# A change to a kernel

A Trainium2 kernel in raw Bass. Each change is traced through the code before it is run; then its result is given, and at the end why.

## The inputs

From the reference program:

~~~python
D_MODEL = 1024
BATCH = 1
SEQ = 256
DEPTH = 2
DEC_BATCH = 1
DEC_SEQ = 1024
PAST_LEN = 256
GRID_W = 64
N_EVEN = (DEPTH + 1) // 2
N_ODD = DEPTH // 2
A_WIDTH = D_MODEL // 2
A_GROUPS = 4
A_GROUP_DIM = A_WIDTH // A_GROUPS
CHUNK = 128
B_HEADS = 4
B_DK = (D_MODEL // 2) // B_HEADS
B_DV = (D_MODEL // 2) // B_HEADS
RET_CHUNK = 128
ROPE_BASE = 10000.0
ROPE_PAIRS_AXIS = B_DK // 4
POOL_WINDOWS = (2, 4, 8, 16)
POOL_GROUPS = len(POOL_WINDOWS)
POOL_DIM = D_MODEL // POOL_GROUPS
D_FF = 4 * D_MODEL
EPS = 1e-6
QK_W = B_HEADS * B_DK
V_W = B_HEADS * B_DV
IN_SPLITS = (A_WIDTH, 2 * A_WIDTH, 2 * A_WIDTH + QK_W, 2 * A_WIDTH + 2 * QK_W,
             2 * A_WIDTH + 2 * QK_W + V_W, 2 * A_WIDTH + 2 * QK_W + 2 * V_W)
IN_WIDTH = 2 * A_WIDTH + 2 * QK_W + 3 * V_W
OUT_WIDTH = A_WIDTH + V_W
kernel_name = "hybrid_gmlp_retention_pool_diffusion_step"
_drawn_inputs = setup_inputs
def setup_inputs(seed: int = 0) -> dict:
    key = jax.random.key(seed)
    ks = jax.random.split(key, 24)
    f32 = jnp.float32
    nrm = lambda k, shape, s: jax.random.normal(k, shape, f32) * s
    gammas = 1.0 - 2.0 ** (-5.0 - jnp.arange(B_HEADS, dtype=f32))
    decay_base = jnp.log(-jnp.log(gammas))
    return {
        "x_prompt": nrm(ks[0], (BATCH, SEQ, D_MODEL), 1.0),
        "x_sample": nrm(ks[1], (DEC_BATCH, DEC_SEQ, D_MODEL), 1.0),
        "state_ret": nrm(ks[2], (DEC_BATCH, N_EVEN, 2, B_HEADS, B_DK, B_DV), 0.5),
        "c": nrm(ks[3], (DEC_BATCH, D_MODEL), 1.0),
        "c_ctx": nrm(ks[4], (D_MODEL,), 1.0),
        "ada_w": nrm(ks[5], (DEPTH, D_MODEL, 6 * D_MODEL), 0.5 * D_MODEL ** -0.5),
        "ada_b": nrm(ks[6], (DEPTH, 6 * D_MODEL), 0.01),
        "norm_mix": 1.0 + nrm(ks[7], (DEPTH, D_MODEL), 0.05),
        "norm_mlp": 1.0 + nrm(ks[8], (DEPTH, D_MODEL), 0.05),
        "mlp_w1": nrm(ks[9], (DEPTH, D_MODEL, D_FF), D_MODEL ** -0.5),
        "mlp_w2": nrm(ks[10], (DEPTH, D_FF, D_MODEL), D_FF ** -0.5),
        "ev_w_in": nrm(ks[11], (N_EVEN, D_MODEL, IN_WIDTH), D_MODEL ** -0.5),
        "ev_w_s": nrm(ks[12], (N_EVEN, A_GROUPS, CHUNK, CHUNK), CHUNK ** -0.5),
        "ev_b_s": 1.0 + nrm(ks[13], (N_EVEN, A_GROUPS, CHUNK), 0.1),
        "ev_vnorm": 1.0 + nrm(ks[14], (N_EVEN, A_GROUPS, A_GROUP_DIM), 0.05),
        "ev_decay": decay_base[None, None, :] + nrm(ks[15], (N_EVEN, 2, B_HEADS), 0.1),
        "ev_w_out": nrm(ks[16], (N_EVEN, OUT_WIDTH, D_MODEL), OUT_WIDTH ** -0.5),
        "od_w_pool": nrm(ks[17], (N_ODD, POOL_GROUPS, POOL_DIM, POOL_DIM), POOL_DIM ** -0.5),
        "od_pool_scale": 1.0 + nrm(ks[18], (N_ODD, D_MODEL), 0.1),
        "final_norm": 1.0 + nrm(ks[19], (D_MODEL,), 0.05),
    }
def setup_inputs(seed=0):
    import zlib
    import numpy as np
    out = dict(_drawn_inputs(seed))
    spreads = {}
    factors = {'ev_b_s': 3.946,
     'ev_vnorm': 7.988,
     'state_ret': 2.749,
     'norm_mlp': 2.959,
     'od_pool_scale': 3.259}
    for name, (base, spread) in spreads.items():
        noise = np.random.default_rng([zlib.crc32(name.encode()), seed]).standard_normal(out[name].shape)
        drawn = base * np.exp(spread * noise) if base else spread * noise
        out[name] = __import__('jax').numpy.asarray(drawn.astype(out[name].dtype))
    for name, factor in factors.items():
        out[name] = (out[name] * factor).astype(out[name].dtype)
    return out
~~~

## The kernel

This version passes the check below. Parts that the changes do not touch are left out, as marked.

~~~python
import numpy as np
import concourse.bass as bass
from concourse import mybir
F32 = mybir.dt.float32
F32R = mybir.dt.float32r
ALU = mybir.AluOpType
ACT = mybir.ActivationFunctionType
P = 128
D = 1024
DT = D // P
SAMPLE, PROMPT = 1024, 256
T = SAMPLE + PROMPT
# ... lines 13 to 16 left out
F = 4096
UC = 256
NCH = F // UC
# ... lines 20 to 37 left out
U_MLP = [U_OUT + N_OUT, U_OUT + N_OUT + 2 * NCH + 1]
U_ONE = U_MLP[1]
# ... lines 40 to 42 left out
ADA_BATCH = NMOD // NCH
# ... lines 44 to 48 left out
ADA_OUT_AT = {1: (0, 0), 2: (0, 1), 3: (0, 2), 4: (0, 3), 7: (1, 0), 8: (1, 1), 9: (1, 2), 10: (1, 3),
# ... lines 50 to 79 left out
FAST = [range(1, NCH - 1), range(0)]
HD = DT // 2
FACTORS = {1: ("A11", "B11"), 2: ("A12", "B21"), 3: ("S4", "B22"), 4: ("A22", "T4"), 5: ("S1", "T1"), 6: ("S2", "T2"),
           7: ("S3", "T3")}
# ... lines 84 to 91 left out
LO_ORDER = ["B11", "B21", "T1", "T2", "B22", "T3", "T4", "p0", "p1"]
# ... lines 93 to 95 left out
def products(l, ch):
    if not isinstance(ch, int):
        return FAST_GRP * ch + (GRP - FAST_GRP) if len(FAST[l]) else GRP * ch
    return GRP * ch + (FAST_GRP - GRP) * sum(1 for c in FAST[l] if c < ch)
def halves(l, ch):
    if not isinstance(ch, int):
# ... lines 102 to 110 left out
def advances_before(s):
    return sum(1 for a in ADVANCE if a < s)
PLAIN = 2
NSUP = NCH // 2
Q_PASS = 4 * (NCH - PLAIN)
F_PASS = 4 * HD
W_PASS = U_ONE + NCH
M_AT = {"1": 1, "2": 2, "5": 3, "6": 4, "p0": 5, "7": 6, "p1": 7, "4": 8, "3": 9}
A_AT = {"u1": 1, "u5": 2, "u2": 3, "p0r": 4, "p0": 5, "p1r": 6, "p1": 7, "B21r": 8, "B21": 9}
D_AT = {"s11": 1, "B11": 2, "s22": 3, "B22": 4, "s12": 5, "B12": 6, "T1": 7, "T3": 8, "T2": 9, "T4": 10}
PIECES = ("B11", "B21", "p", "T2", "T1", "T3", "B22", "T4")
Q = {name: i for i, name in enumerate(PIECES)}
PLAIN_BLOCKS = (END_BLOCKS, (1, 0, 2))
PLAIN_NAME = {(0, 0): "B11", (1, 0): "B21", (0, 1): "B12", (1, 1): "B22", (0, 2): "p0", (1, 2): "p1"}
SEQ2 = ("1", "2", "pa", "pb", "6", "5", "7", "3", "4")
PER2 = HD * len(SEQ2)
SECOND_W = {"1": "A11", "2": "A12", "6": "S2", "5": "S1", "7": "S3", "3": "S4", "4": "A22"}
SECOND_M = {"1": "B11", "2": "B21", "6": "T2", "5": "T1", "7": "T3", "3": "B22", "4": "T4"}
SECOND_TO = {"1": (0, 0), "2": (0, 0), "pa": (2, 0), "pb": (2, HD), "6": (1, 0), "5": (1, HD), "7": (1, HD), "3": (1, 0),
             "4": (0, HD)}
SAME_BANK = {"1": ("4", 1), "2": ("3", 1), "pa": ("2", 0), "pb": ("pa", 0), "6": ("1", 0), "5": ("pb", 0), "7": ("6", 0),
             "3": ("5", 0), "4": ("7", 0)}
SAME_TILE = {"1": ("2", 1), "2": ("1", 0), "pa": ("pa", 1), "pb": ("pb", 1), "6": ("3", 1), "5": ("7", 1), "7": ("5", 0),
# ... lines 134 to 140 stand in the diff
M2_END = PER2 * (NSUP - 1)
LAST_BANK = (4, 5, 2, 3)
YT_KB = (48, 52, 56, 60, 72, 76, 32, 36, 16, 20)
def first_mm(ch):
    return 6 * ch if isinstance(ch, int) and ch < PLAIN else 9 * ch - 3 * PLAIN
def first_act(ch):
    return 12 * ch if isinstance(ch, int) and ch < PLAIN else 9 * ch + 3 * PLAIN
def first_dve(ch):
# ... lines 149 to 154 stand in the diff
def after(eng, sem, n):
    if isinstance(n, int) and n <= 0:
        return
    eng.wait_ge(sem, n)
def build(nc, ctx, x_prompt, x_sample, state_ret, c, c_ctx, ada_w, ada_b, norm_mix, norm_mlp, mlp_w1, mlp_w2,
          ev_w_in, ev_w_s, ev_b_s, ev_vnorm, ev_decay, ev_w_out, od_w_pool, od_pool_scale, final_norm,
          small_const, pos_const, rope_const, y_prompt, y_sample, new_state):
    KB = 1024
    base = (nc.sbuf_base + 31) // 32 * 32
    def at(name, kb, shape, dt=F32):
        return nc.alloc_sbuf_tensor_at(name, shape, dt, offset=base + int(kb * KB))
    A_H, A_L, A_X, A_M, A_E, A_R0, A_R1, A_ST, A_AD, A_V, A_C = 0, 40, 80, 120, 140, 160, 176, 192, 200, 204, 217
    hH = at("hH", A_H, [P, DT, T], F32R)
    hL = at("hL", A_L, [P, DT, T], F32R)
    X = at("X", A_X, [P, DT, T])
    midH = at("midH", A_M, [P, HT, T], F32R)
    midL = at("midL", A_M + 10, [P, HT, T], F32R)
    ringH = [at(f"ringH{i}", a, [P, 2048], F32R) for i, a in enumerate((A_R0, A_R1))]
    ringL = [at(f"ringL{i}", a + 8, [P, 2048], F32R) for i, a in enumerate((A_R0, A_R1))]
    stage = at("stage", A_ST, [P, 2048])
    hs_b = [at(f"hs{i}", A_E + 4 + 2 * i, [P, 512]) for i in range(2)]
    sq_b = [at("sq0", A_E + 13, [P, 512]), at("sq1", A_V + 11, [P, 512])]
    xtok = at("xtok", A_H, [P, NT, D])
# ... lines 178 to 258 left out
    O_KB = {"p": 0, "B11": 2, "B22": 4, "T1": 6, "T2": 8, "T3": 10, "B21": 12, "T4": 14}
    out1 = {name: at(f"mid{name}", A_E + 4 + kb, [P, 512]) for name, kb in O_KB.items()}
    u1, u5, out1["B12"], s4 = (at(name, A_AD + 2 * i, [P, 512]) for i, name in enumerate(("u1", "u5", "u2", "s4")))
    u2 = out1["B12"]
    full00, full01, full11 = (at(name, kb, [P, HD, 512]) for name, kb in (("full00", A_M + 8), ("full01", A_M + 16), ("full11", A_M)))
    SUM_KB = ((A_H + 16, A_L + 16), (A_M + 8, A_M + 16))
    qsH = [at(f"qsH{c}", a, [P, 4, 512], F32R) for c, (a, _) in enumerate(SUM_KB)]
    qsL = [at(f"qsL{c}", b, [P, 4, 512], F32R) for c, (_, b) in enumerate(SUM_KB)]
    qsF = [at(f"qsF{c}", b, [P, 4, 512]) for c, (_, b) in enumerate(SUM_KB)]
    F_KB = {"B11": 0, "p": 8, "B21": 40, "T2": 48, "T1": 24, "T3": 32, "B22": 64, "T4": 72}
# ... lines 269 to 276 left out
    S = [[at("SF0", A_AD, [P, HEADS, P]), at("SF1", A_AD + 2, [P, HEADS, P])],
         [at("SB0", A_M + 18, [P, HEADS, P]), at("SB1", A_V + 8, [P, HEADS, P])]]
# ... lines 279 to 306 left out
    w_raw, w_hi, w_lo, a_raw, a_acc, a_mm = sem("w_raw"), sem("w_hi"), sem("w_lo"), sem("a_raw"), sem("a_acc"), sem("a_mm")
# ... lines 308 to 334 left out
    m_mm, m_act, m_dve = sem("m_mm"), sem("m_act"), sem("m_dve")
    q_add, q_hi, q_lo = sem("q_add"), sem("q_hi"), sem("q_lo")
# ... lines 337 to 374 left out
    def h_part(q, part, d, tb):
        if q == 3:
            return (h1H, h1L)[part][tb][:, d, :]
        return (hH, hL)[part][:, d, cols(tb)]
    MID_PART = {"B11": (0, 0), "B21": (1, 0), "T1": (0, 1), "B22": (1, 1), "T2": (0, 0), "T3": (1, 0), "p0": (0, 2), "p1": (1, 2)}
    def hidden(name):
        if name == "T4":
# ... lines 382 to 384 left out
    def weight(l, name, d):
        if name[0] == "S":
            i = int(name[1]) - 1
            return tuple(m[:, i, d * P:(d + 1) * P] for m in (sumH, sumL))
        k, n0 = int(name[2]) - 1, HD * (int(name[1]) - 1)
        return tuple(r[(U_MLP[l] + 1) % 2][:, k * D + (n0 + d) * P:k * D + (n0 + d + 1) * P] for r in (ringH, ringL))
    def mid_at(s, name, c=None):
        if c is None:
            return m_dram[bass.ds(s, 1), Q[name]].rearrange("s p c n -> (s p) c n")
        return m_dram[bass.ds(s, 1), Q[name], :, c, :].rearrange("s p n -> (s p) n")
    def first_weight(slot, name, k):
        if name[0] == "S":
            i = int(name[1]) - 1
            return tuple(m[:, i, k * P:(k + 1) * P] for m in (qsH[0], qsL[0]))
        f, kk = int(name[1]) - 1, HD * (int(name[2]) - 1) + k
        return tuple(r[slot][:, kk * UC + f * P:kk * UC + (f + 1) * P] for r in (ringH, ringL))
    def quarter(raw, name):
        f, k0 = int(name[1]) - 1, HD * (int(name[2]) - 1)
        return raw[:, :].rearrange("p (k n) -> p k n", k=DT)[:, k0:k0 + HD, f * P:(f + 1) * P]
    def second_weight(c, name, d):
        if name[0] == "S":
            i = int(name[1]) - 1
            return tuple(m[:, i, d * P:(d + 1) * P] for m in (qsH[c], qsL[c]))
        k, n0 = int(name[2]) - 1, HD * (int(name[1]) - 1)
        return tuple(r[(U_ONE + c) % 2][:, k * D + (n0 + d) * P:k * D + (n0 + d + 1) * P] for r in (ringH, ringL))
    def rows_of(m, i):
        return m[:, :].rearrange("p (k n) -> p k n", k=HT)[:, :, 512 * i:512 * (i + 1)]
    def slot_free(U):
        if U < 2:
            return (ada0_mm, 8)
        if U <= U_OUT + 1:
            return (in_mm, IN_CUM[U - 1])
        if U <= U_MLP[0] + 1:
            return (out_mm, NTB * HT * (U - 2 - U_OUT + 1))
        if U == U_POOL:
            return (m1_mm[0], NTB * HT * NCH)
        if U == U_POOL + 1:
            return (m2_mm[0], products(0, NCH))
        return (pool_mm, GRP)
    block = ctx.enter_context(nc.Block())
    @block.sync
    def _(sp):
        def raw(U, view, split=DT):
            after(sp, w_lo, U)
            sp.dma_start(stage[:, :].rearrange("p (k n) -> p k n", k=split), view).then_inc(w_raw, 16)
        def raw_static(U):
            if U < U_OUT:
                raw(U, win_v[:, :, IN_UNITS[U][2]:IN_UNITS[U][2] + UC])
            elif U < U_MLP[0]:
                raw(U, wout_v[:, :, (U - U_OUT) * UC:(U - U_OUT + 1) * UC])
# ... lines 435 to 527 left out
        for k in range(2, NT):
            state_loads(k)
            gate_loads(k)
            part, g = (hH, hL)[k % 2], (k - 2) // 2
            sp.dma_start(part[:, g, :].bitcast(F32), a_dram[k % 2][:, g, :]).then_inc(a_back, 16)
# ... lines 533 to 551 left out
        with sp.Fori(1, NCH - 1) as ch:
            mlp0_loads(ch, lambda: raw_mlp(0, ch + 1, 0), lambda: raw_mlp(0, ch + 1, 1))
        mlp0_loads(NCH - 1, lambda: raw_static(U_POOL), lambda: raw_static(U_MLP[1]))
# ... lines 555 to 557 left out
        def w1_load(ch):
            sp.wait_ge(w_lo, U_ONE + ch)
            sp.wait_ge(q_add, 4 * ch - 8)
# ... lines 561 to 566 left out
        def plain_stores(ch):
            a0, names = first_act(ch), [PLAIN_NAME[(f, tb)] for tb in PLAIN_BLOCKS[ch] for f in range(HT)]
            for g, name in enumerate(names):
                if name in ("B11", "B21", "B22", "p1"):
                    sp.wait_ge(m_act, a0 + 2 * (g + 1))
                    mid_store(0, ch, name[0] if name == "p1" else name, name[0] if name == "p1" else name)
                if ch == 1 and name == "B21":
                    w1_load(3)
            for i, name in enumerate(("T1", "T3", "T2", "T4")):
                sp.wait_ge(m_dve, first_dve(ch) + i + 1)
                mid_store(0, ch, name, name)
        def first_stores(s, c):
            ch = 2 * s + c
            sp.wait_ge(m_dve, first_dve(ch) + D_AT["B11"])
            mid_store(s, c, "B11", "B11")
            sp.wait_ge(m_dve, first_dve(ch) + D_AT["B22"])
            mid_store(s, c, "B22", "B22")
            if not isinstance(s, int):
                w1_load(ch + 2)
            elif c == 0:
                sp.wait_ge(w_lo, U_ONE + NCH)
                sp.wait_ge(q_add, 4 * (NCH - PLAIN))
# ... lines 589 to 591 left out
            sp.wait_ge(m_act, first_act(ch) + A_AT["B21"])
            mid_store(s, c, "B21", "B21")
            if isinstance(s, int):
                sp.wait_ge(m_dve, first_dve(ch) + D_AT["B12"])
                mid_store(s, c, "T1", "B12")
            else:
                for name in ("T1", "T3", "T2", "T4"):
# ... lines 599 to 610 left out
        last = NCH - 1
        sp.wait_ge(m_mm, first_mm(last) + M_AT["1"])
        for name in PIECES:
            sp.wait_ge(*out_done(name, 2))
        mid_load(0, "B11")
        mid_load(0, "B21")
        sp.wait_ge(m_mm, first_mm(last) + M_AT["2"])
        mid_load(0, "p")
        mid_load(0, "T2")
        for p, ds, signal in (("5", slice(0, 3), x_kept), ("6", slice(3, 4), x_kept), ("7", slice(4, 6), x_again),
                              ("7", slice(6, 8), x_again)):
            sp.wait_ge(m_mm, first_mm(last) + M_AT[p])
# ... lines 623 to 627 left out
        sp.wait_ge(m_mm, first_mm(last) + M_AT["3"])
        for name in ("T1", "T3", "B22", "T4"):
            mid_load(0, name)
        for name in PIECES:
            sp.wait_ge(*out_done(name, (NCH if name in ("B11", "B21", "B22", "p", "T1") else NCH - 2)))
        def second_loads(s, plain=False):
            sp.wait_ge(m2_mm[1], at2(s, "1", 3))
            mid_load(s + 1, "B11")
            sp.wait_ge(m2_mm[1], at2(s, "2", 3))
            mid_load(s + 1, "B21")
            sp.wait_ge(w_lo, W_PASS + 4 * s + 4)
            sp.wait_ge(q_add, Q_PASS + 8 * s + 8)
            w2_load(s + 1, 0)
            w2_load(s + 1, 1)
            for p, name in (("pb", "p"), ("6", "T2"), ("5", "T1"), ("7", "T3"), ("3", "B22"), ("4", "T4")):
                if plain and name in ("T2", "T3", "T4"):
# ... lines 644 to 657 left out
    def _(act):
        def split_hi(U, free, slot):
            act.wait_ge(w_raw, 16 * (U + 1))
            act.wait_ge(*free)
            nc.scalar.activation(ringH[slot][:, :], stage[:, :], ACT.Copy).then_inc(w_hi, 1)
# ... lines 663 to 678 left out
        def split_hi_half(U, half):
# ... lines 680 to 682 left out
            e = nc.scalar.activation(ringH[U % 2][:, hs], stage[:, hs], ACT.Copy)
            if half == 1:
                e.then_inc(w_hi, 1)
        def apply_hi(tb):
            act.wait_ge(gain_ok, 1)
            for d in range(DT):
# ... lines 689 to 692 left out
                nc.scalar.activation(hH[:, d, cols(tb)], hs_b[i % 2][:, 0:TB[tb][1]], ACT.Copy).then_inc(h_hi, 1)
# ... lines 694 to 718 left out
        for b in range(4):
            act.wait_ge(ada0_mm, 2 * (b + 1))
            nc.scalar.activation(mod_rows[0:2, 512 * b:512 * (b + 1)], bank[b][0:2, :], ACT.Copy).then_inc(row_ok, 1)
            if b == 1:
                act.wait_ge(w_raw, 16)
                nc.scalar.activation(ringH[0][:, :], stage[:, :], ACT.Copy).then_inc(w_hi, 1)
        def swap_halves(hd):
            after(act, rot_ok, hd - 1)
            unit = [(k, h) for k, h, _, _ in IN_UNITS].index(("qk"[hd // HEADS], hd % HEADS // HT))
# ... lines 728 to 731 left out
        for ui, (kind, half, _, tok) in enumerate(IN_UNITS):
            for g in range(IN_GROUPS[ui]):
# ... lines 734 to 746 left out
                if tok:
# ... lines 748 to 751 left out
                    elif kind == "val":
# ... lines 753 to 755 left out
                        ev = nc.scalar.activation(val[:, g, lo:hi], src, ACT.Copy)
# ... lines 757 to 761 left out
                else:
# ... lines 763 to 771 left out
                    else:
# ... lines 773 to 775 left out
                        ev = nc.scalar.activation(qk[:, hd, cols(tb)], src, ACT.Copy,
# ... lines 777 to 796 left out
        for k in range(NT + 3):
            m = k - 3
            if 0 <= m < NT:
                act.wait_ge(bt_mm, m + 1)
                nc.scalar.activation(hH[:, HEADS:DT, m * P:(m + 1) * P],
                                     bank[6 + m % 2][:, :].rearrange("p (h i) -> p h i", h=HEADS), ACT.Copy).then_inc(b_hi, 1)
# ... lines 803 to 837 left out
        def pool_tile_hi(j):
            c = STAT[2]
            act.wait_ge(t_rs, j + 1)
            nc.scalar.activation(tH[END_TILES[j]][:, :], tile_pair(2, j)[:, :], ACT.Copy, scale=ysum[:, j, c + 2:c + 3]).then_inc(t_hi, 1)
        def pooled_hi(n):
            nth, g = UNITS[n]
            w, cond = TB[END_BLOCKS[nth]][1:]
            for f in range(HT):
# ... lines 846 to 852 left out
                nc.scalar.activation(pH[:, n % 2, f, 0:w], pF[:, f, 0:w], ACT.Copy).then_inc(p_hi, 1)
# ... lines 854 to 862 left out
        for d in range(DT):
            norm_hi(1, 1, d)
            if d in (2, 3, 5, 6):
                tile_square(1, (2, 3, 5, 6).index(d) + 6)
        tile_sd(1, 2)
        def mlp(l, ch, first=False, last=False):
# ... lines 869 to 871 left out
            def hidden_hi(g):
# ... lines 873 to 876 left out
                act_ = nc.scalar.activation(midH[:, g % HT, cols(tb)], r_b[g % 3][:, 0:TB[tb][1]], ACT.Copy)
# ... lines 878 to 903 left out
        def mlp_fast(l, ch):
# ... lines 905 to 913 left out
            def high(name, src=None):
                hi, _, full = hidden(name)
                nc.scalar.activation(hi, full if src is None else src, ACT.Copy).then_inc(mid_hi[l], 1)
            split_hi(U + 1, (m2_mm[l], products(l, ch)), (U_MLP[l] + 1) % 2)
            act.wait_ge(s_add[l], 4 * ch)
            nc.scalar.activation(sumH[:, :, :], sumF[:, :, :], ACT.Copy).then_inc(s_hi[l], 1)
            relu(0, r_b[0][:, :])
            act.wait_ge(sqr_ok[l], n0 + 1)
            high("B11", r_b[0][:, :])
            relu(1, r_b[1][:, :])
            act.wait_ge(sqr_ok[l], n0 + 2)
            high("B21", r_b[1][:, :])
            relu(2, r_b[2][:, :])
            act.wait_ge(t_full[l], 4 * ch - 3)
            high("T1")
            relu(3, hidden("B22")[2])
            square(3, hidden("B22")[2])
            act.wait_ge(t_full[l], 4 * ch - 2)
            high("T2")
            act.wait_ge(sqr_ok[l], n0 + 4)
            high("B22")
# ... lines 935 to 937 left out
            high("T3")
            high("T4")
# ... lines 940 to 947 left out
        with act.Fori(1, NCH - 1) as ch:
            mlp_fast(0, ch)
        mlp(0, NCH - 1, last=True)
# ... lines 951 to 979 left out
        for d in range(DT):
            norm_hi(3, 1, d)
            if d in (2, 3, 5, 6):
                tile_square(3, (2, 3, 5, 6).index(d) + 6)
        tile_sd(3, 2)
        def plain_group(ch, g):
# ... lines 986 to 988 left out
            act.wait_ge(m_mm, first_mm(ch) + g + 1)
            if ch > 0:
                if name == "B12":
                    act.wait_ge(m_dve, first_dve(ch - 1) + 2)
                else:
                    act.wait_ge(*out_done("p" if tb == 2 else name, ch))
                    act.wait_ge(m_dve, first_dve(ch - 1) + {"B11": 1, "B22": 3, "B21": 4}.get(name, 1))
            nc.scalar.activation(dst, bank[g][:, 0:w], ACT.Relu).then_inc(m_act, 1)
            act.wait_ge(m_act, first_act(ch) + 2 * g + 1)
            nc.scalar.activation(dst, dst, ACT.Square).then_inc(m_act, 1)
        def quarter_hi(i):
            g = G_ORDER[i]
            for k in range(HD):
                act.wait_ge(g_full, HD * G_FULL[g] + k + 1)
                nc.scalar.activation(gH[g][:, k, :], gF[g][:, k, :], ACT.Copy).then_inc(g_hi, 1)
        def sum1_hi(ch, i):
            act.wait_ge(q_add, 4 * ch - 8 + i)
            nc.scalar.activation(qsH[0][:, i - 1, :], s4[:, :] if i == 4 else qsF[0][:, i - 1, :], ACT.Copy).then_inc(q_hi, 1)
        def copied(dst, src):
            nc.scalar.activation(dst[:, :], src[:, :], ACT.Copy).then_inc(m_act, 1)
        def relu_squared(dst, src, at):
            nc.scalar.activation(dst, src, ACT.Relu).then_inc(m_act, 1)
            act.wait_ge(m_act, at)
            nc.scalar.activation(dst, dst, ACT.Square).then_inc(m_act, 1)
        def w2_high(s, c, part):
            act.wait_ge(w2_raw[c], 16 * NT + 16 * s + 16)
            nc.scalar.activation(rows_of(ringH[(U_ONE + c) % 2], part), rows_of(stages[c], part), ACT.Copy).then_inc(w_hi, 1)
# ... lines 1016 to 1024 stand in the diff
            m0, a0, d0, end = first_mm(ch), first_act(ch), first_dve(ch), isinstance(s, int) and c == 1
            act.wait_ge(m_mm, m0)
            sum1_hi(ch, 4)
            act.wait_ge(m_mm, m0 + M_AT["1"])
            act.wait_ge(m_dve, first_dve(ch - 1) + D_AT["s22"])
# ... lines 1030 to 1035 stand in the diff
            act.wait_ge(m_dve, first_dve(ch - 1) + D_AT["B22"])
            copied(u5, bank[2])
            act.wait_ge(m_mm, m0 + M_AT["6"])
            if isinstance(s, int) and c == 1:
                act.wait_ge(*out_done("T1", ch))
            act.wait_ge(m_dve, d0 if isinstance(s, int) and c == 1 else d0 - 2)
            copied(u2, bank[2 - 2])
            act.wait_ge(m_mm, m0 + M_AT["p0"])
            act.wait_ge(*out_done("p", ch))
            relu_squared(out1["p"][:, 0:UC], bank[3][:, 0:UC], a0 + A_AT["p0r"])
# ... lines 1046 to 1057 stand in the diff
            relu_squared(out1["B21"][:, :], bank[0][:, :], a0 + A_AT["B21r"])
        def second_pass(s, plain=False):
            act.wait_ge(m2_mm[1], PER2 * s) if not isinstance(s, int) or s > 0 else act.wait_ge(m_mm, first_mm(NCH - 1) + 9)
            if not isinstance(s, int) or s > 0:
                w2_high(s, 0, 1)
                w2_high(s, 1, 1)
            mid_high(s, "B22")
            mid_high(s, "T4")
            act.wait_ge(m2_mm[1], at2(s, "pa", 3))
            w2_high(s + 1, 0, 0)
            w2_high(s + 1, 1, 0)
            mid_high(s + 1, "B11")
            mid_high(s + 1, "B21")
            mid_high(s + 1, "p")
            if plain:
                mid_high(s + 1, "T1")
                return
            mid_high(s + 1, "T2")
            sum2_hi(s + 1, 1)
            sum2_hi(s + 1, 2)
            mid_high(s + 1, "T1")
            sum2_hi(s + 1, 3)
            mid_high(s + 1, "T3")
            sum2_hi(s + 1, 4)
        split_hi(U_ONE + 1, slot_free(U_ONE + 1), (U_ONE + 1) % 2)
        plain_group(0, 0)
        plain_group(0, 1)
        for d in range(DT):
            norm_hi(3, 2, d)
        for g in range(2, 6):
            plain_group(0, g)
        split_hi(U_ONE + 2, (m_mm, first_mm(1)), U_ONE % 2)
        quarter_hi(0)
        plain_group(1, 0)
        quarter_hi(1)
# ... lines 1093 to 1119 stand in the diff
        with act.Fori(1, NSUP - 2) as s:
            second_pass(s)
        second_pass(NSUP - 2, plain=True)
        act.wait_ge(m2_mm[1], M2_END)
        w2_high(NSUP - 1, 0, 1)
        w2_high(NSUP - 1, 1, 1)
        mid_high(NSUP - 1, "B22")
        for j in range(NT):
            act.wait_ge(yt_mm, j + 1)
            nc.scalar.activation(sq_end[:, :], pair[END_PAIR[j]][:, :], ACT.Square, accum_out=ysum[:, j, 0:1]).then_inc(yt_sum, 1)
            act.wait_ge(yt_sum, j + 1)
            nc.scalar.activation(ysum[:, j, 1:2], ysum[:, j, 0:1], ACT.Sqrt, bias=eps_t[:, :], scale=1.0 / D).then_inc(yt_sd, 1)
    @block.gpsimd
    def _(pool):
        def split_lo(U, slot=None):
            slot = U % 2 if slot is None else slot
            pool.wait_ge(w_hi, U + 1)
            nc.gpsimd.tensor_tensor(ringL[slot][:, :], stage[:, :], ringH[slot][:, :].bitcast(F32),
                                    ALU.subtract).then_inc(w_lo, 1)
        def add_square(i):
            t, d = BY_BLOCK[i]
            if d == 0:
                return
# ... lines 1143 to 1249 left out
        def mlp_fast(l, ch):
            U = U_MLP[l] + 2 * ch
            a11, a21, a12, a22 = (stage[:, 512 * i:512 * (i + 1)] for i in range(4))
            s1, s2, s3, s4 = (sumF[:, i, :] for i in range(4))
# ... lines 1254 to 1260 left out
            nc.gpsimd.tensor_tensor(s4, a12, s2, ALU.subtract).then_inc(s_add[l], 1)
# ... lines 1262 to 1268 left out
        with pool.Fori(1, NCH - 1) as ch:
            mlp_fast(0, ch)
        mlp(0, NCH - 1, last=True)
# ... lines 1272 to 1281 left out
        def sum1_lo(ch, i):
            pool.wait_ge(q_hi, 4 * ch - 8 + i)
            nc.gpsimd.tensor_tensor(qsL[0][:, i - 1, :], s4[:, :] if i == 4 else qsF[0][:, i - 1, :],
                                    qsH[0][:, i - 1, :].bitcast(F32), ALU.subtract).then_inc(q_lo, 1)
        def next_sums(ch, c, m0=None):
            a11, a21, a12, a22 = (quarter(stage, name) for name in ("A11", "A21", "A12", "A22"))
            f1, f2, f3 = (qsF[0][:, i, :].rearrange("p (k n) -> p k n", k=HD) for i in range(3))
            f4 = s4[:, :].rearrange("p (k n) -> p k n", k=HD)
            q0 = 4 * ch - 8
            pool.wait_ge(w_raw, 16 * (U_ONE + ch + 1))
            if m0 is not None:
                pool.wait_ge(m_mm, m0 + M_AT["5"])
            nc.gpsimd.tensor_tensor(f1, a21, a22, ALU.add).then_inc(q_add, 1)
            if m0 is not None:
                pool.wait_ge(m_mm, m0 + M_AT["6"])
            pool.wait_ge(q_add, q0 + 1)
            nc.gpsimd.tensor_tensor(f2, f1, a11, ALU.subtract).then_inc(q_add, 1)
            split_lo(U_ONE + ch, (U_ONE + c) % 2)
            if m0 is not None:
                pool.wait_ge(m_mm, m0 + M_AT["7"])
            nc.gpsimd.tensor_tensor(f3, a11, a21, ALU.subtract).then_inc(q_add, 1)
            pool.wait_ge(q_add, q0 + 2)
            nc.gpsimd.tensor_tensor(f4, a12, f2, ALU.subtract).then_inc(q_add, 1)
            for i in (1, 2, 3):
                sum1_lo(ch, i)
        def first_pass(s, c):
            ch = 2 * s + c
            sum1_lo(ch, 4)
            if not (isinstance(s, int) and c == 1):
# ... lines 1311 to 1340 stand in the diff
                return
            pool.wait_ge(m2_mm[1], at2(s, "5", 3))
            sum2(s + 1, 1)
            sum2(s + 1, 2)
            pool.wait_ge(m2_mm[1], at2(s, "7", 3))
            sum2(s + 1, 3)
            pool.wait_ge(m2_mm[1], at2(s, "3", 3))
            sum2(s + 1, 4)
        pool.wait_ge(w_lo, U_ONE + 1)
        pool.wait_ge(pool_ev, GRP)
        for k in range(HD):
            quarter_add(full00, 0, k, k)
        split_lo(U_ONE + 1, (U_ONE + 1) % 2)
        for k in range(HD):
            quarter_add(full01, 1, k, k)
        for k in range(HD):
            quarter_add(full11, 1, HD + k, k)
        pool.wait_ge(g_add, 3 * HD)
        pool.wait_ge(m_mm, first_mm(1) + HT)
        next_sums(2, 0)
        with pool.Fori(1, NSUP - 1) as s:
            first_pass(s, 0)
# ... lines 1363 to 1376 stand in the diff
        second_pass(NSUP - 2, plain=True)
        w2_low(NSUP - 1, 0, 1)
        w2_low(NSUP - 1, 1, 1)
    @block.vector
    def _(dve):
        V = nc.vector
        def rstd(tb):
            dve.wait_ge(rms_ok, tb + 1)
            V.reciprocal(acc[:, cols(tb)], acc[:, cols(tb)]).then_inc(rstd_ok, 1)
        def gains(q):
            l, m = q // 2, q % 2
            v0 = (32 if m else 16) + DT * l
            V.scalar_tensor_tensor(out=gain[q][:, :, :], in0=mod[:, l, 3 * DT * m + DT:3 * DT * m + 2 * DT, :], scalar=1.0,
                                   in1=vec[:, v0:v0 + DT].unsqueeze(2).to_broadcast([P, DT, 2]),
                                   op0=ALU.add, op1=ALU.mult).then_inc(gain_ok, 1)
        def mods(l, j0, j1, col, nth, copies=2):
            V.tensor_tensor(mod[:, l, j0:j1, :],
                            ADA_BANK[:, col:col + 2 * copies * (j1 - j0)].rearrange("p (j c r) -> p j c r", c=2, r=copies)[:, :, :, 0],
                            adab[:, NMOD * l + j0:NMOD * l + j1].unsqueeze(2).to_broadcast([P, j1 - j0, 2]),
                            ALU.add).then_inc(mod_ok, 1)
            dve.wait_ge(mod_ok, nth)
        def apply(tb):
            w, cond = TB[tb][1:]
# ... lines 1400 to 1416 left out
        def ada_part(batch, pr, part, parts, tiles=ADA_BATCH):
            if part == 0:
# ... lines 1419 to 1421 left out
            for i in range(per * part, per * (part + 1)):
# ... lines 1423 to 1431 left out
        def update(mm, n, ev, src, gate_ap, t, d, own=None):
# ... lines 1433 to 1620 left out
        for i in range(PAIRS * (N_OUT - 1)):
            out_update(i)
            if i in ADA_OUT_AT:
                b, part = ADA_OUT_AT[i]
                ada_part(BATCHES_IN + b, 1, part, 4, len(ADA_OUT_TILES[b]))
# ... lines 1626 to 1652 left out
        def pool_mods():
            dve.wait_ge(a_mm, BATCHES_L0 + NCH)
# ... lines 1655 to 1698 left out
        def mlp_fast(l, ch):
# ... lines 1700 to 1703 left out
            def lower(name, src=None):
                hi, lo, full = hidden(name)
                dve.wait_ge(mid_hi[l], h0 + LO_ORDER.index(name) + 1)
# ... lines 1707 to 1712 left out
            def ada(part):
                if l == 0:
                    ada_part(BATCHES_L0 + ch, 1, part, 4)
            b11, b21, b12 = (r[:, :] for r in r_b)
            t1, t2, t3, t4, b22 = (hidden(name)[2] for name in ("T1", "T2", "T3", "T4", "B22"))
            square(0)
            lower("B11", b11)
# ... lines 1720 to 1722 left out
            lower("B21", b21)
# ... lines 1724 to 1736 left out
            lower("T1")
            dve.wait_ge(t_full[l], 4 * ch - 1)
            lower("T2")
# ... lines 1740 to 1743 left out
            lower("B22")
            lower("T3")
            lower("T4")
# ... lines 1747 to 1753 left out
        with dve.Fori(1, NCH - 1) as ch:
            mlp_fast(0, ch)
        mlp(0, NCH - 1, last=True)
# ... lines 1757 to 1763 left out
        dve.wait_ge(w_hi, U_MLP[1] + 1)
        V.tensor_tensor(ringL[U_MLP[1] % 2][:, :], stage[:, :], ringH[U_MLP[1] % 2][:, :].bitcast(F32), ALU.subtract).then_inc(w_lo, 1)
# ... lines 1766 to 1792 left out
        def quarter_four(part):
            g2, g4 = gF["G2"], gF["G4"]
            for k in range(HD):
                dve.wait_ge(g_full, HD * (2 + part) + k + 1)
                if part == 0:
# ... lines 1798 to 1805 left out
        def mid_sums(s, c, d0):
            b11, b12, b21, b22, t1, t2, t3, t4 = (out1[n][:, :] for n in ("B11", "B12", "B21", "B22", "T1", "T2", "T3", "T4"))
# ... lines 1808 to 1810 left out
            stored("T1")
            V.tensor_tensor(t1, b12, b11, ALU.subtract).then_inc(m_dve, 1)
            stored("T3")
            V.tensor_tensor(t3, b22, b12, ALU.subtract).then_inc(m_dve, 1)
            stored("T2")
            dve.wait_ge(m_dve, d0 + 1)
            V.tensor_tensor(t2, b22, t1, ALU.subtract).then_inc(m_dve, 1)
            stored("T4")
            dve.wait_ge(m_dve, d0 + 3)
            V.tensor_tensor(t4, b21, t2, ALU.subtract).then_inc(m_dve, 1)
        def first_pass(s, c):
            ch = 2 * s + c
            m0, a0, d0 = first_mm(ch), first_act(ch), first_dve(ch)
            def total(name, buf, src, p, copy):
                dve.wait_ge(m_mm, m0 + M_AT[p])
# ... lines 1826 to 1834 left out
            relu_squared("B11", u1)
            total("s22", u5, bank[0], "7", "u5")
            relu_squared("B22", u5)
            if isinstance(s, int) and c == 1:
                mid_low(0, "B11")
                mid_low(0, "B21")
            total("s12", u2, bank[2], "3", "u2")
            relu_squared("B12", u2)
            if not isinstance(s, int):
                dve.wait_ge(m_dve, d0 + D_AT["B12"])
                dve.wait_ge(m_act, a0 + A_AT["B21"])
                mid_sums(s, c, d0 + D_AT["B12"])
        def mid_low(s, name, n=None):
            dve.wait_ge(f_hi, F_PASS + 8 * s + (PIECES.index(name) if n is None else n) + 1)
            V.tensor_tensor(fL[name][:, :, :], fF[name][:, :, :], fH[name][:, :, :].bitcast(F32), ALU.subtract).then_inc(f_lo, 1)
        def second_pass(s, plain=False):
            for p in SEQ2:
                t, d0 = SECOND_TO[p]
                own, back = SAME_TILE[p]
                for d in range(HD):
                    if isinstance(s, int) and s == 0 and own != p and back == 1 or isinstance(s, int) and s == 0 and own == p:
# ... lines 1856 to 1865 left out
                for name, ahead in (LOW_FIRST if isinstance(s, int) and s == 0 else LOW_AFTER).get(p, ()):
                    if plain and ahead and name in ("T2", "T3"):
                        continue
                    if plain and name == "T1":
# ... lines 1870 to 1889 left out
        mid_low(0, "T2")
# ... lines 1891 to 1894 left out
        mid_low(NSUP - 1, "B22", 4)
# ... lines 1896 to 1901 left out
    def _(pe):
# ... lines 1903 to 1927 left out
        for i in range(8):
# ... lines 1929 to 1933 left out
            if i in (0, 3, 5):
                total((0, 3, 5).index(i))
# ... lines 1936 to 1942 left out
        def state_keys(st):
            j = ADVANCE.index(st)
# ... lines 1945 to 1952 left out
        def state_values(st):
            j = ADVANCE.index(st)
# ... lines 1955 to 1966 left out
        for ui, (kind, half, _, tok) in enumerate(IN_UNITS):
            pe.wait_ge(w_lo, ui + 1)
# ... lines 1969 to 2021 left out
        def out_product(G):
# ... lines 2023 to 2026 left out
            if g == 0:
                pe.wait_ge(w_lo, U + 1)
# ... lines 2029 to 2067 left out
        def pool_tile(j):
            nth = sum(1 for f in FIRST_TILE[1:] if f <= j)
            pe.wait_ge(m2_ev[0], products(0, NCH - 1) + DT * (nth + 1))
# ... lines 2071 to 2073 left out
            else:
                pe.wait_ge(gain_ok, 6) if j else pe.wait_ge(relu_ok[0], NTB * HT * NCH)
# ... lines 2076 to 2112 left out
        def ada_of_chunk(ch):
            c2 = 4 * ADA_BATCH * ch
            ada_total(BATCHES_L0 + ch, ADA_BATCH, 1,
                      lambda i: slice(c2 + i, c2 + i + 2) if isinstance(ch, int) else bass.ds(c2 + i, 2))
# ... lines 2117 to 2125 left out
        def mlp(l, ch, first=False, last=False):
# ... lines 2127 to 2130 left out
            pe.wait_ge(w_lo, UA + 1)
# ... lines 2132 to 2152 left out
            pe.wait_ge(w_lo, UA + 2)
# ... lines 2154 to 2177 left out
        def mlp_fast(l, ch):
# ... lines 2179 to 2186 left out
            def second_product(n):
                p, d = FAST_SEQ[n]
                w_name, m_name = FACTORS[p]
                own = earlier(FAST_BANK, n)
                pe.wait_ge(m2_ev[l], p0 + own + 1)
                pe.wait_ge(mid_lo[l], h0 + LO_ORDER.index(m_name) + 1)
                wH, wL = weight(l, w_name, d)
# ... lines 2194 to 2204 left out
            pe.wait_ge(w_lo, UA + 1)
# ... lines 2206 to 2213 left out
            pe.wait_ge(w_lo, UA + 2)
# ... lines 2215 to 2233 left out
        with pe.Fori(1, NCH - 1) as ch:
            mlp_fast(0, ch)
        mlp(0, NCH - 1, last=True)
        pe.wait_ge(w_lo, U_POOL + 1)
        wH, wL = (r[U_POOL % 2][:, :].rearrange("p (k n) -> p k n", k=DT) for r in (ringH, ringL))
        def pool_band(n):
# ... lines 2240 to 2243 left out
            for f in range(HT):
                d = HT * g + f
                out = bank[2 + f]
                if n == 0:
                    pe.wait_ge(m2_ev[0], products(0, NCH - 1) + 22)
# ... lines 2249 to 2268 left out
        def pool_product(n):
# ... lines 2270 to 2272 left out
            if n == 0:
                pe.wait_ge(m2_ev[0], products(0, NCH))
# ... lines 2275 to 2289 left out
        def plain_chunk(ch):
            aH, aL = (r[(U_ONE + ch) % 2][:, :].rearrange("p (k n) -> p k n", k=DT) for r in (ringH, ringL))
            pe.wait_ge(w_lo, U_ONE + ch + 1)
            for nth, tb in enumerate(PLAIN_BLOCKS[ch]):
                for f in range(HT):
# ... lines 2295 to 2299 left out
                    for k in range(DT):
# ... lines 2301 to 2304 left out
                        if k == DT - 1:
                            mm.then_inc(m_mm, 1)
                        if ch == 0:
                            norm_step(3, G1_HOOKS.get((g, k)))
        def first_pass(s, c):
            ch = 2 * s + c
            a0, d0, slot = first_act(ch), first_dve(ch), (U_ONE + c) % 2
            def quarter_product(out, w_name, part, first):
                if part[0] == "G":
                    pe.wait_ge(g_lo, HD * (G_ORDER.index(part) + 1))
                for k in range(HD):
                    wH, wL = first_weight(slot, w_name, k)
                    if part[0] == "G":
                        mH, mL = gH[part][:, k, :], gL[part][:, k, :]
                    else:
                        mH, mL = (h_part(3, i, HD * (int(part[1]) - 1) + k, int(part[2]) - 1) for i in range(2))
                    mm = pair_pass(out, wH, wL, mH, mL, first and k == 0, True, chained=True)
                mm.then_inc(m_mm, 1)
            def prompt_product(f):
# ... lines 2324 to 2326 left out
                mm.then_inc(m_mm, 1)
            pe.wait_ge(w_lo, U_ONE + ch + 1)
            pe.wait_ge(m_act, a0 - 1)
            quarter_product(bank[0][:, :], "A11", "B11", True)
            quarter_product(bank[1][:, :], "A12", "B21", True)
            pe.wait_ge(m_dve, first_dve(ch - 1) + D_AT["s12"])
            pe.wait_ge(q_lo, 4 * ch - 7)
            quarter_product(bank[2][:, :], "S1", "G1", True)
            pe.wait_ge(m_act, a0 + A_AT["u1"])
            pe.wait_ge(q_lo, 4 * ch - 6)
            quarter_product(bank[0][:, :], "S2", "G2", False)
            prompt_product(0)
            pe.wait_ge(m_act, a0 + A_AT["u2"])
            pe.wait_ge(q_lo, 4 * ch - 5)
            quarter_product(bank[0][:, :], "S3", "G3", False)
            prompt_product(1)
            pe.wait_ge(m_dve, d0 + D_AT["s22"])
            quarter_product(bank[0][:, :], "A22", "G4", False)
            pe.wait_ge(q_lo, 4 * ch - 4)
            quarter_product(bank[2][:, :], "S4", "B22", False)
        def second_pass(s):
            for p in SEQ2:
                same, back = SAME_BANK[p]
                b0 = 0 if p in ("1", "6", "7", "4") else HD
# ... lines 2351 to 2363 stand in the diff
                        if c == 0 and back == 1 and isinstance(s, int) and s == 0:
                            if p == "1" and d == 0:
                                pe.wait_ge(m_act, first_act(NCH - 1) + A_AT["B21r"])
                            if p == "1" and d == 2:
                                pe.wait_ge(m_dve, first_dve(NCH - 1) + D_AT["s12"])
                        elif c == 0:
                            pe.wait_ge(m2_ev[1], at2(s - back, same, d))
                        if name == "p":
                            out = bank[b0 + d][:, 0:UC]
                            for k in range(HT):
                                wH, wL = second_weight(c, f"A{1 if p == 'pa' else 2}{k + 1}", d)
                                mH, mL = (m["p"][:, c, k * UC:(k + 1) * UC] for m in (fH, fL))
                                mm = pair_pass(out, wH, wL, mH, mL, c == 0 and k == 0, c == 1 and k == HT - 1)
                        else:
                            wH, wL = second_weight(c, w_name, d)
                            mm = pair_pass(bank[b0 + d][:, :], wH, wL, fH[name][:, c, :], fL[name][:, c, :],
                                           c == 0 and p in ("1", "2", "5"), True, chained=True)
                        if c == 1:
                            mm.then_inc(m2_mm[1], 1)
        def last_second():
            s = NSUP - 1
            names = {0: ("B11", "B21"), 1: ("T1", "B22"), 2: ("p", "p")}
            pe.wait_ge(w_lo, W_PASS + 4 * s + 2)
            for i, (t, d) in enumerate(BY_END):
# ... lines 2388 to 2390 left out
                for c in range(2):
                    if i == HD:
                        pe.wait_ge(w_lo, W_PASS + 4 * s + c + 3)
# ... lines 2394 to 2418 left out
def constants():
# ... lines 2420 to 2428 left out
    rows, cs = np.meshgrid(j, j, indexing="ij")
    pos = np.stack([np.maximum(cs - rows, 0), np.maximum(rows - cs, 0), cs + 1, P - cs], axis=1).astype(np.float32)
# ... lines 2431 to 2455 left out
~~~

## The check

Each version is built for the chip and then run in the instruction-level simulator with its race detector on. The run must end, and the outputs must be finite and agree with the reference within bounds. A version can fail by a data race, a semaphore race, a deadlock, NaN or inf, wrong values, a read of memory that it has not written, or a refusal by the build. The simulator fills memory that was never written with NaN and refuses most reads of bytes that still belong to an earlier tile. The race detector takes semaphore waits and drains, with what follows from them, as order. Queue order serves between TensorE's matmuls and transposes, except in the row-tile case below; on another engine it does not order a compute instruction's write after an earlier compute instruction's read, whatever the distance. It also counts as data races, when nothing orders them, two engines on one PSUM bank and 32-partition quadrant, reads included; two matmuls from different row tiles of one tiling mode into one bank and quadrant; and two Pool instructions in which different Q7 cores both read or both write the same 16 partitions, the cores being counted from each operand's start partition. A wait on an engine's compute instruction covers its earlier compute instructions. Most reads of SBUF or PSUM bytes last written under another tensor's name are refused, padding included.

## Change 1, to the kernel above

~~~diff
--- before.py
+++ after.py
@@ -134,7 +134,8 @@
              "3": ("6", 0), "4": ("4", 1)}
 LOW_AFTER = {"1": [("B22", 0)], "2": [("T4", 0)], "pb": [("B11", 1)], "6": [("B21", 1)], "5": [("p", 1)], "7": [("T2", 1)],
              "3": [("T1", 1)], "4": [("T3", 1)]}
-LOW_FIRST = {**LOW_AFTER, "1": [], "2": [("T1", 0)], "pa": [("T3", 0)], "pb": [("B22", 0), ("T4", 0), ("B11", 1)]}
+LOW_FIRST = {**LOW_AFTER, "1": [], "2": [], "pb": [("T1", 0)], "6": [("T3", 0)], "5": [("B22", 0), ("T4", 0), ("B11", 1)],
+             "7": [("B21", 1), ("p", 1), ("T2", 1)]}
 G_ORDER = ("G1", "G2", "G3", "G4")
 G_FULL = {"G1": 0, "G2": 2, "G3": 1, "G4": 4}
 S_LOW = ("S2", "S1", "S3", "S4")
@@ -149,6 +150,13 @@
     if isinstance(ch, int) and (ch < PLAIN or ch == NCH - 1):
         return 4 * ch if ch < PLAIN else 10 * ch - 6 * PLAIN - 4
     return 10 * ch - 6 * PLAIN
+def w2_at(s, c, part):
+    return W_PASS + 4 * s + (2 * c + part if isinstance(s, int) and s == 0 else 2 * part + c) + 1
+def sum2_at(s, i, c):
+    return Q_PASS + 8 * s + (4 * c + i if isinstance(s, int) and s == 0 else 2 * i + c - 1)
+def sum2_lo_at(s, name, c):
+    n = S_LOW.index(name)
+    return Q_PASS + 8 * s + (4 * c + n if isinstance(s, int) and s == 0 else 2 * n + c) + 1
 def at2(s, p, d):
     return PER2 * s + HD * SEQ2.index(p) + d + 1
 END_NEED = [M2_END + DT * (1 + (0 if n >= NS else 1 + n // 4)) for n in END_TILES]
@@ -1016,9 +1024,9 @@
         def mid_high(s, name):
             act.wait_ge(*in_done(name, s + 1))
             nc.scalar.activation(fH[name][:, :, :], fF[name][:, :, :], ACT.Copy).then_inc(f_hi, 1)
-        def sum2_hi(s, i):
-            for c in range(2):
-                act.wait_ge(q_add, Q_PASS + 8 * s + 2 * i + c - 1)
+        def sum2_hi(s, i, cs=range(2)):
+            for c in cs:
+                act.wait_ge(q_add, sum2_at(s, i, c))
                 nc.scalar.activation(qsH[c][:, i - 1, :], qsF[c][:, i - 1, :], ACT.Copy).then_inc(q_hi, 1)
         def first_pass(s, c):
             ch = 2 * s + c
@@ -1030,6 +1038,7 @@
             copied(u1, bank[0])
             if end:
                 w2_high(0, 0, 0)
+                w2_high(0, 0, 1)
             else:
                 split_hi(U_ONE + ch + 1, (m_mm, m0), (U_ONE + c + 1) % 2)
             act.wait_ge(m_mm, m0 + M_AT["5"])
@@ -1046,12 +1055,16 @@
             if end:
                 mid_high(0, "B11")
                 mid_high(0, "B21")
+                sum2_hi(0, 1, (0,))
+                sum2_hi(0, 2, (0,))
             else:
                 sum1_hi(ch + 1, 1)
                 sum1_hi(ch + 1, 2)
                 sum1_hi(ch + 1, 3)
             act.wait_ge(m_mm, m0 + M_AT["p1"])
             relu_squared(out1["p"][:, UC:2 * UC], bank[4][:, 0:UC], a0 + A_AT["p1r"])
+            if end:
+                sum2_hi(0, 3, (0,))
             act.wait_ge(m_mm, m0 + M_AT["4"])
             act.wait_ge(*out_done("B21", ch))
             act.wait_ge(m_dve, d0)
@@ -1093,27 +1106,26 @@
         plain_group(1, 1)
         quarter_hi(2)
         plain_group(1, 2)
-        quarter_hi(3)
         plain_group(1, 3)
+        for i in (1, 2):
+            sum1_hi(2, i)
         plain_group(1, 4)
         plain_group(1, 5)
-        for i in (1, 2, 3):
-            sum1_hi(2, i)
+        sum1_hi(2, 3)
+        quarter_hi(3)
         with act.Fori(1, NSUP - 1) as s:
             first_pass(s, 0)
             first_pass(s, 1)
         first_pass(NSUP - 1, 0)
         first_pass(NSUP - 1, 1)
         act.wait_ge(m_mm, first_mm(NCH - 1) + M_AT["4"])
-        w2_high(0, 1, 0)
-        w2_high(0, 0, 1)
-        w2_high(0, 1, 1)
         mid_high(0, "p")
         mid_high(0, "T2")
-        sum2_hi(0, 1)
-        sum2_hi(0, 2)
-        sum2_hi(0, 3)
-        sum2_hi(0, 4)
+        w2_high(0, 1, 0)
+        w2_high(0, 1, 1)
+        sum2_hi(0, 4, (0,))
+        for i in (1, 2, 3, 4):
+            sum2_hi(0, i, (1,))
         mid_high(0, "T1")
         mid_high(0, "T3")
         second_pass(0)
@@ -1311,30 +1323,30 @@
                 next_sums(ch + 1, 1 - c, first_mm(ch))
         def w2_low(s, c, part):
             slot = (U_ONE + c) % 2
-            pool.wait_ge(w_hi, W_PASS + 4 * s + 2 * part + c + 1)
+            pool.wait_ge(w_hi, w2_at(s, c, part))
             nc.gpsimd.tensor_tensor(rows_of(ringL[slot], part), rows_of(stages[c], part), rows_of(ringH[slot], part).bitcast(F32),
                                     ALU.subtract).then_inc(w_lo, 1)
-        def sum2(s, i):
-            for c in range(2):
+        def sum2(s, i, cs=range(2)):
+            for c in cs:
                 a11, a21, a12, a22 = (stages[c][:, 512 * j:512 * (j + 1)] for j in range(4))
                 f = [qsF[c][:, j, :] for j in range(4)]
                 if i in (2, 4):
-                    pool.wait_ge(q_add, Q_PASS + 8 * s + (c + 1 if i == 2 else 2 + c + 1))
+                    pool.wait_ge(q_add, sum2_at(s, i // 2, c))
                 a, b, op = {1: (a21, a22, ALU.add), 2: (f[0], a11, ALU.subtract), 3: (a11, a21, ALU.subtract),
                             4: (a12, f[1], ALU.subtract)}[i]
                 nc.gpsimd.tensor_tensor(f[i - 1], a, b, op).then_inc(q_add, 1)
-        def sum2_lo(s):
-            for name in S_LOW:
+        def sum2_lo(s, names=S_LOW, cs=range(2)):
+            for name in names:
                 i = int(name[1])
-                for c in range(2):
-                    pool.wait_ge(q_hi, Q_PASS + 8 * s + 2 * i + c - 1)
+                for c in cs:
+                    pool.wait_ge(q_hi, sum2_at(s, i, c))
                     nc.gpsimd.tensor_tensor(qsL[c][:, i - 1, :], qsF[c][:, i - 1, :], qsH[c][:, i - 1, :].bitcast(F32),
                                             ALU.subtract).then_inc(q_lo, 1)
         def second_pass(s, plain=False):
             if not isinstance(s, int) or s > 0:
                 w2_low(s, 0, 1)
                 w2_low(s, 1, 1)
-            sum2_lo(s)
+                sum2_lo(s)
             w2_low(s + 1, 0, 0)
             w2_low(s + 1, 1, 0)
             if plain:
@@ -1363,14 +1375,22 @@
             first_pass(s, 1)
         first_pass(NSUP - 1, 0)
         first_pass(NSUP - 1, 1)
-        for part in range(2):
-            w2_low(0, 0, part)
-            w2_low(0, 1, part)
+        w2_low(0, 0, 0)
+        w2_low(0, 0, 1)
         pool.wait_ge(w2_raw[0], 16 * NT + 16)
+        for i, p in ((1, "5"), (2, "6"), (3, "7")):
+            pool.wait_ge(m_mm, first_mm(NCH - 1) + M_AT[p])
+            sum2(0, i, (0,))
+        sum2_lo(0, S_LOW[:3], (0,))
+        pool.wait_ge(m_mm, first_mm(NCH - 1) + M_AT["3"])
+        sum2(0, 4, (0,))
+        w2_low(0, 1, 0)
+        w2_low(0, 1, 1)
         pool.wait_ge(w2_raw[1], 16 * NT + 16)
-        pool.wait_ge(m_mm, first_mm(NCH - 1) + M_AT["3"])
         for i in (1, 2, 3, 4):
-            sum2(0, i)
+            sum2(0, i, (1,))
+        sum2_lo(0, S_LOW[3:], (0,))
+        sum2_lo(0, S_LOW, (1,))
         second_pass(0)
         with pool.Fori(1, NSUP - 2) as s:
             second_pass(s)
@@ -2351,13 +2371,13 @@
                 for c in range(2):
                     if p in ("pa", "pb"):
                         name = "p"
-                        pe.wait_ge(w_lo, W_PASS + 4 * s + (2 if p == "pb" else 0) + c + 1)
+                        pe.wait_ge(w_lo, w2_at(s, c, int(p == "pb")))
                     else:
                         name, w_name = SECOND_M[p], SECOND_W[p]
                         if w_name[0] == "S":
-                            pe.wait_ge(q_lo, Q_PASS + 8 * s + 2 * S_LOW.index(w_name) + c + 1)
+                            pe.wait_ge(q_lo, sum2_lo_at(s, w_name, c))
                         else:
-                            pe.wait_ge(w_lo, W_PASS + 4 * s + (2 if w_name == "A22" else 0) + c + 1)
+                            pe.wait_ge(w_lo, w2_at(s, c, int(w_name == "A22")))
                     if c == 0:
                         pe.wait_ge(f_lo, F_PASS + 8 * s + PIECES.index(name) + 1)
                     for d in range(HD):
~~~

### Trace

1. Hunks in order.
 - `LOW_FIRST`: moves DVE low halves (`f_lo`) for pass s=0 to later products.
 - `w2_at`, `sum2_at`, `sum2_lo_at`: counts for `w_hi`/`w_lo`, `q_add`/`q_hi` and `q_lo`, with a separate order at s=0.
 - `sum2_hi`: takes a chunk list `cs`.
 - ACT `first_pass`, `end` branches: adds `w2_high(0, 0, 1)` and three `sum2_hi(0, i, (0,))`.
 - ACT plain groups: moves `quarter_hi(3)` (`g_hi`) and `sum1_hi(2, i)` (`q_hi`). ACT tail: reorders `w2_high` and `sum2_hi`.
 - Pool `w2_low`, `sum2`, `sum2_lo`: new counts and lists. `second_pass`: `sum2_lo(s)` only for s>0.
 - Pool tail: interleaves c=0 sums and lows before c=1.
 - PE `second_pass`: waits use the helpers.

2. `LOW_FIRST`. The order of `f_lo` increments after B11, B21, p and T2 must be T1, T3, B22, T4, as in `PIECES`. The new dictionary gives T1 at "pb", T3 at "6", B22 and T4 at "5", then B11 and p of the next pass. `SEQ2` runs 1, 2, pa, pb, 6, 5, 7, 3, 4. Product "5" needs T1, emitted one product before; "7" needs T3, emitted two before; "3" and "4" need B22 and T4, emitted at "5". Could PE and DVE wait on each other? DVE emits T1 in the trip for "pb", and PE finishes "pb" without T1, so no cycle appears in the printed lines. The left-out body of the DVE loop is not judged.

3. `w2_at`. W_PASS = U_ONE+16. At s=0 it gives (c0,part0) +1, (c0,part1) +2, (c1,part0) +3, (c1,part1) +4. ACT issues `w2_high(0, 0, 0)`, `(0, 0, 1)`, later `(0, 1, 0)`, `(0, 1, 1)`: the same order. Pool `w2_low` follows it too. At s=1 the formula gives W_PASS+4+2·part+c+1, which is the old one. Is the ring slot free for the early part 1? Chunk 15 uses slot (U_ONE+1)%2, while `w2_high(0, 0, ...)` writes slot U_ONE%2, last used by chunk 14. ACT has already waited on `m_mm` at m0+1, beyond chunk 14. That one closes.

4. `sum2_at`. Q_PASS = 4·14 = 56. `next_sums(15)` ends `q_add` at 52+4 = 56, so the base agrees. Pool issues c0 sums 1,2,3,4 (57..60), then c1 sums 1..4 (61..64); `sum2_at(0,i,c)` = 56+4c+i agrees. ACT issues `sum2_hi` c0 1,2,3, then `(0, 4, (0,))`, then c1 1..4: `q_hi` 57..64 in the same order. `sum2` waits for i=4 on `sum2_at(s, 2, c)`: 58 at s=0, c=0, and at s=1, c=0 it is 56+8+3, the old number.

5. `sum2_lo_at`. Pool's order is c0 S2, S1, S3 (57..59), then c0 S4 (60), then c1 S2, S1, S3, S4 (61..64). The helper gives 56+4c+n+1, in agreement. For s≥1 it is 56+8s+2n+c+1, matching names outside and chunks inside.

6. Are the c=0 sum buffers free when the new early sums write them? The waits are `m_mm` at "5" (3), "6" (4) and "7" (6) for slots 0, 1 and 2. PE's S1, S2 and S3 products precede those counts and themselves wait on `q_lo` 4·15-7 = 53, 54, 55, so `sum1_lo` is complete as well. Slot 3 waits for "3" (9). These orders hold on ACT's `qsH[0]` too, since ACT waits on `q_add`.

7. Plain-group reorder. `sum1_hi(2, 1)` now waits on `q_add` 1 after `plain_group(1, 3)`. Pool's `next_sums(2, 0)` waits on `m_mm` at first_mm(1)+HT and on `w_hi` from the already issued `split_hi(U_ONE + 2, ...)`; neither depends on groups 4 or 5. `quarter_hi(3)` is still the fourth to increment `g_hi`. DVE's G4 lines are left out, so a cycle through them cannot be checked here.

8. Aliasing of the sums. The declarations are `qsL = [at(f"qsL{c}", b, [P, 4, 512], F32R) ...]` and `qsF = [at(f"qsF{c}", b, [P, 4, 512]) ...]`, both at the same `b`: A_L+16 = 56 KiB for c=0. Row i of each covers the same 2 KiB. `sum2_lo` therefore replaces a sum by its low half in place: `tensor_tensor(qsL[c][:, i - 1, :], qsF[c][:, i - 1, :], qsH...)`. Does anything read `qsF[0]` after its low half has been formed?

9. The new Pool tail, run by hand for c=0: `sum2(0, 1)` writes `qsF0` row 0; `sum2(0, 2)` reads row 0 and writes row 1; `sum2(0, 3)` writes row 2. Then `sum2_lo(0, S_LOW[:3], (0,))` runs S2, S1, S3, since `S_LOW = ("S2", "S1", "S3", "S4")`. S2 waits `q_hi` ≥ 58 and writes `qsL0` row 1 (58 to 60 KiB). After that comes `sum2(0, 4, (0,))`, with operands `4: (a12, f[1], ALU.subtract)`, and `f[1]` is `qsF[0][:, 1, :]`: those same bytes, now the residue S2 minus its high half, written under the name `qsL0`.

10. Could some line put S2 back, or place the sum before the low? Between them stand only `m_mm` at "3", which leads further from it, and `q_add` 58, met by the sum that was overwritten. Pool is a single program here and issues the low first. In the passing order all four sums came before `sum2_lo(s)`, and `next_sums` likewise forms f4 before `sum1_lo`. In the new code for c=1 the four sums precede the lows, so only c=0 is hit.

11. Consequences. The check refuses most reads of bytes last written under another tensor's name, and `qsF0` row 1 was last written as `qsL0`. Were it allowed, S4 would become a12 minus a tiny residue, giving wrong values in the second-matrix product. Is the read also unordered? No wait on `q_lo` stands between the low's write and it. The Trainium skill's GPSIMD page says each core starts its next instruction after its own share and serves its own partitions, so each core meets its own earlier write; the stale name is the firmer fault.

12. Weighing. Counts, slots and PSUM-side orders agree. The read of `f[1]` in `sum2(0, 4, (0,))` after the low half of S2 was stored over it is in program order and so occurs on every schedule. A race report on that pair and wrong values rank behind it. The forecast is a refused read of bytes that now belong to `qsL0`.

Verdict before the run: it reads memory that it has not written, or goes out of bounds (chance of passing: 4 in 100).

### Result

The version failed with a data race.

~~~text
RaceCondition: Single-core race (core 0)
READ(qsF0_222) without proper synchronization with prior op WRITE(qsL0_220) which is Pool instruction #415, but this READ is only synchronized with Pool instructions through #414.
Prior Instruction I-3424 :  PL TensorTensor wait:S[q_hi]>=58 out=[dt.float32r@qsL0_220_set+512:[[2048, 128], [1, 512]]] in=[dt.float32@qsF0_222_set+512:[[2048, 128], [1, 512]], dt.float32@qsH0_218_set+512:[[2048, 128], [1, 512]]] op=AluOpType.subtract  update:S[q_lo]++1
Current Instruction I-3431 :  PL TensorTensor wait:S[q_add]>=58 out=[dt.float32@qsF0_222_set+1536:[[2048, 128], [1, 512]]] in=[dt.float32@stage_58_set+1024:[[2048, 128], [1, 512]], dt.float32@qsF0_222_set+512:[[2048, 128], [1, 512]]] op=AluOpType.subtract  update:S[q_add]++1
~~~

## Trying a fix

Step 9 found it: I-3424, Pool #415, is the S2 low half on `qsL0`; I-3431 is `sum2(0, 4, (0,))` reading `qsF0` row 1. The repair tried here forms S4 first, then completes its read before the lows, keeping count order and the wait for product "3".

~~~diff
--- before.py
+++ after.py
@@ -1382,7 +1382,8 @@
             pool.wait_ge(m_mm, first_mm(NCH - 1) + M_AT[p])
             sum2(0, i, (0,))
-        sum2_lo(0, S_LOW[:3], (0,))
         pool.wait_ge(m_mm, first_mm(NCH - 1) + M_AT["3"])
         sum2(0, 4, (0,))
+        pool.wait_ge(q_add, sum2_at(0, 4, 0))
+        sum2_lo(0, S_LOW[:3], (0,))
         w2_low(0, 1, 0)
         w2_low(0, 1, 1)
~~~

S4 now reads S2 while it is still whole, and `q_add` 60 closes that read before the low half overwrites it. `q_add` and `q_lo` keep their sequences, and product "3" of chunk 15 needs only `q_lo` 56, so no cycle arises. The remaining risk lies in the moved `quarter_hi(3)` and the later DVE low halves, whose partner lines are partly left out. Chance of passing: 82 in 100.

The patched version passed the check.

The run confirms that forming S4 before the lows removes the race, and that the moved groups and low halves, in doubt in the forecast, pass; the patched version was not run on a chip. The patch cures the fault. The added wait on `q_add` was not tested alone, and `next_sums` passes without one. The first three c=0 lows of pass s=0 now wait for product "3" of chunk 15. Forming S4 in `s4` before the lows, as `next_sums` does, might avoid that wait.

## Why change 1 failed

The deciding rule is the check's: between compute instructions, order comes from waits and drains, with what follows from them, and queue order serves only TensorE's matmuls and transposes, except in the row-tile case. A Pool read of what an earlier Pool instruction wrote therefore needs a wait that covers the write, or an explicit drain. Before the change, all four sums preceded `sum2_lo(s)`, so no sum read a stored low half.

A chip would likely be harmed (not run): the Trainium skill makes each Q7 core strict FIFO on its own partitions, so S4 would become a12 minus the low residue of S2.

The trace in hindsight. Steps 8 to 10 reach the exact pair; step 11 picks the wrong kind of failure. It notes that no wait on `q_lo` stands between, then sets the race aside because each core meets its own earlier write, and calls the stale name "the firmer fault". That core argument concerns the chip. The stated check counts waits and drains as order and, among compute instructions, exempts only TensorE's matmuls and transposes, so the `q_add` wait, met before the low was issued, already showed a race. It was assumed without checking that the name refusal comes ahead of the race report. Whether it would also have fired is not run.

Step 2 miscounts: `LOW_FIRST` emits T1 at "pb", two products before "5", since "6" lies between. It also says "B11 and p of the next pass" and omits B21 and T2, which stand at "7" with p. Step 10 says that only two waits stand between the pair; the lows of S1 and S3 also wait there, on `q_hi` 57 and 59, which ACT reaches without the low of S2. None of these slips bears on the failure. The wrong S4 values named in step 11 come from the same lines, and the patched version does not have them.

To carry over. When Pool work is reordered around a low half stored over its own full sum, check that every Pool reader of the full sum is issued before the store, with a wait that covers it or an explicit drain between, and that waits order a reader on another engine before it. If a Pool reader is issued after the store, it reads the low half, and without a wait that covers the store, or an explicit drain, it is also a race, since under this check Pool queue order does not order the pair.
